# A change to a kernel

A Trainium2 kernel in raw Bass. Each change is traced through the code before it is run; then its result is given, and at the end why.

## The inputs

From the reference program:

~~~python
D_MODEL = 1024
BATCH = 1
SEQ = 512
DEPTH = 2
DEC_BATCH = 8
DEC_SEQ = 4
PAST_LEN = 512
PAGE_SIZE = 128
N_A_LAYERS = DEPTH // 2
N_B_LAYERS = DEPTH - N_A_LAYERS
D_FF = -(-8 * D_MODEL // (3 * 256)) * 256
CHUNK = 128
D_A = 2 * D_MODEL
A_GROUPS = 8
HEAD_DIM = 64
N_HEADS = D_MODEL // HEAD_DIM
N_KV_HEADS = 4
Q_PER_KV = N_HEADS // N_KV_HEADS
ROPE_DIM = HEAD_DIM // 4
ROPE_THETA = 500000.0
CMP_STRIDE = 16
CMP_LEN = 2 * CMP_STRIDE
SEL_BLOCK = 64
SEL_TOPK = 16
WINDOW = 512
Q_BLOCK = 128
N_BRANCH = 3
EPS = 1e-6
ATTN_SCALE = HEAD_DIM ** -0.5
kernel_name = 'yoco_gmlp_nsa_decode_step'
~~~

The reference program's inputs, by name, type and shape:

~~~text
x_prompt: float32 [1, 512, 1024]
x_sample: float32 [8, 4, 1024]
cache_kv_cmp: float32 [40, 128, 2, 4, 64]
cache_kv_slc: float32 [40, 128, 2, 4, 64]
state_kv_win: float32 [8, 512, 2, 4, 64]
page_table: int32 [8, 4]
norm_mix: float32 [2, 1024]
norm_ffn: float32 [2, 1024]
ffn_w_gate: float32 [2, 1024, 2816]
ffn_w_up: float32 [2, 1024, 2816]
ffn_w_down: float32 [2, 2816, 1024]
a_w_in: float32 [1, 1024, 4096]
a_ln_g: float32 [1, 2048]
a_ln_b: float32 [1, 2048]
a_w_spatial: float32 [1, 8, 128, 128]
a_b_spatial: float32 [1, 8, 128]
a_w_out: float32 [1, 2048, 1024]
kv_norm: float32 [1024]
kv_w: float32 [1024, 1536]
k_norm_cmp: float32 [64]
k_norm_slc: float32 [64]
k_norm_win: float32 [64]
cmp_pos_k: float32 [32, 64]
cmp_pos_v: float32 [32, 64]
cmp_w_k: float32 [32, 64, 64]
cmp_w_v: float32 [32, 64, 64]
b_w_in: float32 [1, 1024, 1072]
b_q_norm: float32 [1, 64]
b_w_out: float32 [1, 1024, 1024]
~~~

## The kernel

This version passes the check below. Parts that the changes do not touch are left out, as marked.

~~~python
import numpy as np
from contextlib import ExitStack
import concourse.bass as bass
from concourse import mybir
F32 = mybir.dt.float32
F32R = mybir.dt.float32r
I32 = mybir.dt.int32
ALU = mybir.AluOpType
ACT = mybir.ActivationFunctionType
AX = mybir.AxisListType
P = 128
D = 1024
KT = D // P
TP, NB, TS = 512, 8, 4
TD = NB * TS
T = TP + TD
HALF = T // 2
TT = TP // P + 1
PAD = TT * P - T
FF = 2816
DA = 2048
GA = 8
NH, NG, R, HD = 16, 4, 4, 64
NBR = 3
PAST, PAGE = 512, 128
PAGES = PAST // PAGE
NPOOL = 40
SUB, NCMP = 16, 31
NSEQ = 1 + NB
EPS = 1e-6
# ... lines 31 to 33 left out
CW = 256
QT = TP // P
TILE_B = T * 4
ACTB = KT * TILE_B + PAD * 4
A_BASE = 1152
A_RAW = A_BASE
A_WH = A_RAW + 2 * KT * CW * 4
A_WL = A_WH + 2 * KT * CW * 4
A_HT = A_WL + 2 * KT * CW * 4
A_P0 = A_HT + KT * TILE_B
A_P1 = A_P0 + 2 * ACTB
A_P2 = A_P1 + 2 * ACTB
A_V = A_P2 + 2 * KT * TILE_B
A_SG = A_V + TT * DA * 4
A_C = A_SG + 2 * TILE_B
C_ID, C_ONE, C_KEPT = 0, 128, 256
C_TRIL, C_BD, C_REP, C_EARLY = 0, 128, 160, 192
C_BONE, C_CAUS, C_CMP = 0, 128, 256
# ... lines 52 to 56 left out
C_LATE = C_HM + NH
# ... lines 58 to 60 left out
    late = np.zeros((P, C_LATE), np.float32)
# ... lines 62 to 77 left out
    row = np.arange(P)
# ... lines 79 to 94 left out
        self.eng, self.sem, self.n, self.turn = eng, sem, 0, 0
    def put(self, ins):
        ins.then_inc(self.sem, 1)
        self.n += 1
    def settle(self):
        self.eng.wait_ge(self.sem, self.turn + self.n)
# ... lines 101 to 104 left out
        self.turn, self.at = i * per, self.n + per
# ... lines 106 to 109 left out
class Plan:
# ... lines 111 to 115 left out
    def take(self, items, units, up=0):
        at = (self.item, self.unit, self.use, self.up)
        self.item += items
        self.unit += units
        self.use += units // 2
        self.up += up
        return at
def build_program(nc, x_prompt, x_sample, cache_kv_cmp, cache_kv_slc, state_kv_win, page_table,
# ... lines 124 to 131 left out
    def at(name, addr, shape, dt=F32):
        return nc.alloc_sbuf_tensor_at(name, shape, dt, offset=addr)
    def sem(name):
        return ctx.enter_context(nc.semaphore(name))
# ... lines 136 to 149 left out
    ptab = at("ptab", A_C + 1632, [1, NB * PAGES], I32)
    knc = at("knc", A_C + 1760, [P, 1])
    cbias = at("cbias", A_C + 1792, [P, 2])
    C_MS, C_RS, C_NIL = 48, 56, 64
    A_X = A_C + 1824
# ... lines 155 to 157 left out
    late = at("late", A_X, [P, C_LATE])
# ... lines 159 to 168 left out
    kvtok = at("kvtok", A_P2, [P, TT, NBR * 512])
    qTn = at("qTn", A_P2 + 30720, [P, KT, T])
    qTr = at("qTr", A_P2 + 30720 + KT * TILE_B, [P, KT, T])
    KTb = at("KTb", A_P2 + 30720 + 2 * KT * TILE_B, [P, 2, 2, PAST])
    knT = at("knT", A_P2 + 38912 + 2 * KT * TILE_B, [P, 2, 2, TD])
    assert A_P2 + 38912 + 2 * KT * TILE_B + 512 <= A_SG
    qtok = at("qtok", A_P0, [P, TT, D])
    gw = at("gw", A_P0 + 20480, [P, KT, 3 * NH])
    ksqt = at("ksqt", A_P0 + 22528, [P, TT, 512])
    qsqt = [at(f"qsqt{j}", A_V + 13312 + 5120 * j, [P, TT, CW]) for j in range(2)]
    gwh = at("gwh", A_V + 24576, [P, KT, 3 * NH], F32R)
    gwl = at("gwl", A_V + 26112, [P, KT, 3 * NH], F32R)
# ... lines 181 to 196 stand in the diff
    Qbd = at("Qbd", A_P1 + 23552, [P, 2, 2, NB, 64])
    PB = [at(f"PB{j}", A_P0 + 4224 * j, [P, 2 * PAST + 32]) for j in range(3)]
    PD = at("PD", A_P0, [P, 2 * (PAST + TD) + 32])
    PTd = at("PTd", A_P0 + 4608, [P, 8, P])
    PTn = at("PTn", A_P0 + 8704, [TD, 3, P])
    od = at("od", A_P0 + 10240, [P, 256])
    assert 3 * 4224 <= 20480 and A_P0 + 29696 + 2232 <= A_P1 and 23552 + 8192 <= 2 * ACTB
    slots = [at(f"cache{j}", a, [P, 2, PAGES, 512])
             for j, a in enumerate((A_WH, A_WL, A_RAW, A_P2 + 30720, A_P2 + 30720 + 16384, A_P2 + 8192))]
    ytok = [at(f"ytok{j}", A_P1 + 4096 * j, [P, D]) for j in range(2)]
    KTd = [KTb, at("KTd1", A_P2, [P, 2, 2, PAST])]
    gtmp = at("gtmp", A_SG + 2048, [P, NB // 2, NH, 3])
    PS = ctx.enter_context(nc.psum_tensor("PS", [P, 8, 512], F32))
    ident = cst[:, C_ID:C_ID + P]
    ones = cst[:, C_ONE:C_ONE + P]
    s_cst, s_misc, s_late = sem("consts_loaded"), sem("gmlp_loaded"), sem("late_loaded")
    s_ptab, s_gw, s_w2, s_ln = sem("page_table_loaded"), sem("gate_weights_loaded"), sem("compression_loaded"), sem("ln_loaded")
    s_x = [sem(f"x_tile{t}_loaded") for t in range(TT)]
    s_gain = sem("gains_loaded")
    v_var, v_scale, c_sq = sem("v_variance"), sem("v_scale_ready"), sem("cmp_deviation_act")
    loaded = [sem("raw0_loaded"), sem("raw1_loaded")]
    w_hi, w_ready = sem("weights_high_done"), sem("weights_split")
    halves = sem("psum_halves_done")
    free = [sem("psum_slot0_free"), sem("psum_slot1_free")]
# ... lines 221 to 228 left out
    dstep, astep = sem("vector_steps"), sem("scalar_steps")
    s_out = sem("outputs_stored")
    tok_done = sem("token_major_stored")
    gate_mm, gate_done = sem("gate_products"), sem("gates_done")
# ... lines 233 to 241 stand in the diff
    a_pt, a_ptd, a_pta, a_o, a_oh = (sem("probs_transposed"), sem("probsT_dve"), sem("probsT_act"),
                                     sem("heads_out"), sem("heads_stored"))
    q_bd, g_sel, g_d = sem("sample_queries"), sem("sample_gate_rows"), sem("sample_gates")
    kv_load = [sem(f"sample_cache{j}") for j in range(6)]
# ... lines 246 to 253 left out
    at_v = plan.take(8, 8)
    at_mix = [plan.take(4, 8, up=8) for c in range(2)]
    at_mixd = [plan.take(4, 4) for c in range(2)]
    THIRDS = [8, 8, 6]
    FFN_ORDER = [("up", 0), ("up", 1), ("down", 0), ("up", 2), ("down", 1), ("down", 2)]
    def take_ffn():
        got = {}
        for kind, c in FFN_ORDER:
            got[kind, c] = plan.take(THIRDS[c], THIRDS[c], up=THIRDS[c]) if kind == "up" else plan.take(4, 4)
        return got
    at_ffn = [take_ffn()]
    at_kv = plan.take(6, 6)
    at_q = plan.take(4, 4)
    at_wo = plan.take(4, 4)
    at_ffn.append(take_ffn())
# ... lines 269 to 274 stand in the diff
    T_END = TK + 2 * TQ
    OUTS = 16 * (NB + 1 + 5 + NB)
    def pair_of(c):
        return (act1, act2)[c % 2]
    def psum_u(ps, mt):
        return PS[:, 4 * ps + 2 * mt:4 * ps + 2 * mt + 2, 0:HALF]
    def cols(x, c, n=1):
        return x[:, bass.ds(c, n), :] if not isinstance(c, int) else x[:, c:c + n, :]
    block = ctx.enter_context(nc.Block())
    @block.sync
    def _(sp):
        def load_item(rs, n, src_lo, src_hi, kn=KT):
            sp.wait_ge(w_ready, n + 1)
# ... lines 288 to 294 left out
        def segment(at, w, turns, c0=0, r0=0, kn=KT, w_b=None):
            item = at[0]
            with sp.Fori(0, turns) as i:
                for s in range(2):
                    if w_b is None:
                        c = sp.snap(c0 + (2 * i + s) * CW)
                        src = block_of(w, r0, kn, c)
                    else:
                        c = sp.snap(c0 + i * CW)
                        src = block_of((w, w_b)[s], r0, kn, c)
# ... lines 305 to 317 left out
        for j, g in enumerate((a_ln_g, a_ln_b)):
            sp.dma_start(ln_gb[:, j, :], g.to_broadcast([P, DA])).then_inc(s_ln, 16)
# ... lines 320 to 322 left out
        sp.dma_start(ptab[:, :], page_table.rearrange("(o b) g -> o (b g)", o=1)).then_inc(s_ptab, 16)
        for b in range(NB):
            sp.dma_start(kv_win_sample[b, 0:PAST - TS], state_kv_win[b, TS:PAST]).then_inc(s_out, 16)
# ... lines 326 to 328 left out
        sp.dma_start(a_v_sample[0].rearrange("b t d -> (b t) d"), vt[0:TD, QT, :]).then_inc(s_out, 16)
# ... lines 330 to 332 left out
        sp.dma_start(late[:, :], c_late).then_inc(s_late, 16)
        for j, g in enumerate((b_q_norm[0], k_norm_slc, k_norm_win)):
            sp.dma_start(hgain[:, j, :], g.rearrange("(o d) -> o d", o=1).to_broadcast([P, HD])).then_inc(s_late, 16)
        for g2 in range(2):
            sp.dma_start(knc[64 * g2:64 * g2 + 64, :], k_norm_cmp.rearrange("(d o) -> d o", o=1)).then_inc(s_late, 16)
        ffn(0)
        segment(at_kv, kv_w, 3)
        segment(at_q, b_w_in[0], 2)
# ... lines 341 to 348 stand in the diff
            sp.dma_start(dst[0].rearrange("(t p) a g d -> p t (a g d)", p=P),
                         kvtok[:, 0:QT, 512 * br:512 * br + 512]).then_inc(s_out, 16)
            if dst_s is not None:
                sp.dma_start(dst_s.rearrange("b t a g d -> (b t) (a g d)"),
                             kvtok[0:TD, QT, 512 * br:512 * br + 512]).then_inc(s_out, 16)
        for b in range(NB):
            sp.dma_start(kv_win_sample[b, PAST - TS:PAST].rearrange("t a g d -> t (a g d)"),
                         kvtok[TS * b:TS * b + TS, QT, 1024:1536]).then_inc(s_out, 16)
# ... lines 357 to 381 stand in the diff
        sp.wait_ge(s_out, OUTS)
        for b in range(3, 6):
            sample(b)
        sp.wait_ge(d_o, 1)
        for b in range(6, NB):
            sample(b)
        sp.wait_ge(d_o, 2)
        with sp.Fori(0, 2) as i:
            for s in range(2):
                c = sp.snap((2 * i + s) * CW)
                n = sp.snap(at_wo[0] + 2 * i + s)
                sp.wait_ge(w_ready, n + 1)
                v = b_w_out[0][:, bass.ds(c, CW)].rearrange("(p g r d) n -> p g d r n", p=2, g=2, r=R)
                for g2 in range(2):
                    for p in range(2):
                        sp.dma_start(raw[64 * g2:64 * g2 + 64, s, R * p:R * p + R, :], v[p, g2]).then_inc(loaded[s], 16)
        ffn(1)
        for t in range(TT):
# ... lines 400 to 402 left out
            dst = y_prompt[0, t * P:(t + 1) * P, :] if t < QT else y_sample.rearrange("b t d -> (b t) d")
            sp.dma_start(dst, ytok[t % 2][0:m, :]).then_inc(y_st[t % 2], 16)
        sp.wait_ge(y_st[0], 48)
        sp.wait_ge(y_st[1], 32)
        sp.wait_ge(s_out, OUTS)
    @block.tensor
    def _(pe):
        def item_a(rs, ps, n, use, X, kn=KT, fresh=None):
            xh, xl = X
            def products(mt, k):
                for W, Xp, last in ((wh, xh, False), (wh, xl, False), (wl, xh, True)):
                    for h in range(2):
                        mm = pe.matmul(PS[:, 4 * ps + 2 * mt + h, 0:HALF], W[:, rs, k, mt * P:mt * P + P],
# ... lines 416 to 431 left out
        def item_b(rs, ps, n, use, X, kn=KT, fresh=None):
            xh, xl = X
            def products(t, k):
                a = k * T + t * P
                for Xp, W in ((xh, wh), (xh, wl), (xl, wh)):
                    mm = pe.matmul(PS[:, 4 * ps + t // 2, t % 2 * CW:t % 2 * CW + CW], Xp[:, a:a + P], W[:, rs, k, :],
# ... lines 438 to 440 left out
            if fresh is None:
                for t in range(TT):
                    if t in (0, QT):
                        pe.wait_ge(free[ps], 2 * use + (t == QT) + 1)
                    for k in range(KT):
                        mm = products(t, k)
                    if t in (QT - 1, QT):
                        mm.then_inc(halves, 1)
            else:
# ... lines 450 to 454 left out
                for t in range(1, TT, 2):
                    for k in range(KT):
                        mm = products(t, k)
                mm.then_inc(halves, 2)
        def segment(item, at, turns, X, kn=KT, fresh=None):
# ... lines 460 to 557 left out
        for h in range(2):
            for k in range(KT):
                for W, Xp, last in ((gwh, act1[0], False), (gwh, act1[1], False), (gwl, act1[0], True)):
                    mm = pe.matmul(PS[0:3 * NH, 5 * h, 0:HALF], W[:, k, :], Xp[:, k * T + h * HALF:k * T + h * HALF + HALF],
                                   start=(k == 0 and W is gwh and Xp is act1[0]), stop=(k == KT - 1 and last))
            mm.then_inc(gate_mm, 1)
        def t_bank(n):
            if n >= 4:
                pe.wait_ge((t_evd, t_eva)[n % 2], (n - 4) // 2 + 1)
# ... lines 567 to 569 left out
        for br in range(2):
            for p in range(2):
                bank = t_bank(n)
                c0 = 512 * (1 + br) + P * p
                for t in range(QT):
                    tr = pe.transpose(PS[:, bank, t * P:t * P + P], kvtok[:, t, c0:c0 + P], ident)
                tr.then_inc(t_done, 1)
                n += 1
        bank = t_bank(n)
        for br in range(2):
            for p in range(2):
                c0 = 512 * (1 + br) + P * p
                tr = pe.transpose(PS[:, bank, (2 * br + p) * TD:(2 * br + p + 1) * TD], kvtok[0:TD, QT, c0:c0 + P],
                                  ident[0:TD, 0:TD])
        tr.then_inc(t_done, 1)
        n += 1
        pe.wait_ge(gate_st, 2)
        for t in range(TT):
            m = P if t < QT else TD
            tr = pe.transpose(PS[0:m, 0, t * 48:t * 48 + 48], gT[:, t * P:t * P + m], ident[0:3 * NH, 0:3 * NH])
        tr.then_inc(gate_tr, 1)
        def turn_queries(t, p, bank):
            m = P if t < QT else TD
            for r in range(R):
                tr = pe.transpose(PS[:, bank, r * P:r * P + m], qtok[0:m, t, (R * p + r) * P:(R * p + r + 1) * P],
                                  ident[0:m, 0:m])
            tr.then_inc(t_done, 1)
        pe.wait_ge(s_late, 16 * 6)
        pe.wait_ge(gate_done, 2)
        for bp in range(NB // 2):
# ... lines 600 to 619 stand in the diff
            pe.wait_ge(k_done, 3 + i // 2)
# ... lines 621 to 676 stand in the diff
            return qt, g, r, g // 2, g % 2
        def scores(u):
            qt, g, r, p, g2 = unit(u)
            lo, hi = 64 * g2, 64 * g2 + 64
# ... lines 681 to 688 left out
            pe.matmul(PS[:, 4, 0:NCMP], qTn[lo:hi, R * p + r, q_cols], kcr[lo:hi, 0, p, :],
                      start=True, stop=True).then_inc(a_s, 1)
        def turn_probs(u):
            qt, g, r, p, g2 = unit(u)
            pe.wait_ge(a_p, 3 * u + 3)
            for br in range(2):
# ... lines 695 to 702 stand in the diff
        def weigh(u):
            qt, g, r, p, g2 = unit(u)
            out = PS[64 * g2:64 * g2 + 64, 7, P:2 * P]
            pe.wait_ge(a_ptd, 2 * u + 2)
            pe.wait_ge(a_pta, u + 1)
            for br in range(2):
                for kt in range(qt + 1):
                    c0 = 512 * (1 + br) + 256 + HD * g
                    pe.matmul(out, kvtok[:, kt, c0:c0 + HD], PTs[:, br, kt * P:kt * P + P],
                              start=(br == 0 and kt == 0), stop=False)
            pe.matmul(out, vc[:, 0, HD * g:HD * g + HD], PTc[:, :], start=False, stop=True).then_inc(a_o, 1)
        pe.wait_ge(t_evd, (TK + TQ + 1) // 2)
        pe.wait_ge(t_eva, (TK + TQ) // 2 + TQ)
        pe.wait_ge(n_done, 1)
        for i in range(UNITS + 3):
            if i < UNITS:
                scores(i)
            if i >= 3:
                weigh(i - 3)
# ... lines 722 to 728 stand in the diff
            for br in range(2):
                for p in range(2):
                    if b >= 1:
                        pe.wait_ge((d_kd, d_ka)[p], 2 * (b - 1) + br + 1)
                    for pg in range(PAGES):
                        tr = pe.transpose(PS[:, 2 * br + p, pg * P:pg * P + P], C[:, br, pg, P * p:P * p + P], ident)
                    tr.then_inc(d_tr, 1)
        def d_scores(b):
            bp, s = b // 2, b % 2
            rows = slice(64 * s, 64 * s + 64)
# ... lines 739 to 748 left out
            for p in range(2):
                mm = pe.matmul(PS[rows, 6, 2 * TD:2 * TD + NCMP], Qbd[:, 0, p, b, :], kcr[:, 1 + b, p, :],
                               start=(p == 0), stop=(p == 1))
            mm.then_inc(d_s, 1)
        def d_turn(bp):
            pe.wait_ge(d_p, 3 * bp + 3)
            for br in range(2):
                for pg in range(PAGES):
                    c0 = br * (PAST + TD) + pg * P
                    pe.transpose(PS[:, br, pg * P:pg * P + P], PD[:, c0:c0 + P], ident)
            for br in range(2):
                c0 = br * (PAST + TD) + PAST
                pe.transpose(PS[0:TD, 2, br * P:br * P + P], PD[:, c0:c0 + TD], ident)
            c0 = 2 * (PAST + TD)
            pe.transpose(PS[0:NCMP, 2, 2 * P:3 * P], PD[:, c0:c0 + NCMP], ident).then_inc(d_pt, 1)
        def d_weigh(bp):
# ... lines 765 to 768 left out
            for s in range(2):
                C = slots[(2 * bp + s) % len(slots)]
                rows = slice(64 * s, 64 * s + 64)
                out = PS[rows, 7, 0:256]
                for br in range(2):
# ... lines 774 to 776 left out
                    c0 = 512 * (1 + br) + 256
                    pe.matmul(out, PTn[:, br, rows], kvtok[0:TD, QT, c0:c0 + 256], start=False, stop=False)
                mm = pe.matmul(out, PTn[0:NCMP, 2, rows], vc[:, 1 + 2 * bp + s, :], start=False, stop=True)
            mm.then_inc(d_o, 1)
        def d_back(bp):
            pe.wait_ge(d_oe, bp + 1)
            for p in range(2):
                tr = pe.transpose(PS[:, 7, 256 + P * p:256 + P * p + P], od[:, P * p:P * p + P], ident)
# ... lines 785 to 803 left out
        segment(item_a, at_wo, 2, act0, fresh=-1)
# ... lines 805 to 845 left out
    def _(act):
# ... lines 847 to 851 left out
        def segment(at, turns, evac, tail=True):
# ... lines 853 to 965 left out
        for br in range(2):
            c0 = 512 * (1 + br)
            act.activation(ksqt[:, :, 256 * br:256 * br + 256], kvtok[:, :, c0:c0 + 256], ACT.Square).then_inc(k_sq, 1)
        act.wait_ge(k_ms, 1)
        act.activation(stats[:, 0:40], stats[:, 0:40], ACT.Sqrt).then_inc(k_sd, 1)
        act.wait_ge(s_gw, 16)
        act.activation(gwh[:, :, :], gw[:, :, :], ACT.Copy).then_inc(gw_hi, 1)
        for q in range(NG):
# ... lines 974 to 980 left out
            act.activation(qsqt[s][:, :, :].rearrange("p t (r d) -> p t r d", d=HD), query(q), ACT.Square).then_inc(k_sq, 1)
            act.wait_ge(k_ms, q + 2)
            r = stats[:, 20 * s:20 * s + 20]
            act.activation(r, r, ACT.Sqrt).then_inc(k_sd, 1)
        for h in range(2):
            act.wait_ge(gate_mm, h + 1)
            act.activation(gT[:, h * HALF:h * HALF + HALF], PS[0:3 * NH, 5 * h, 0:HALF], ACT.Copy).then_inc(gate_st, 1)
        def take(n):
            act.wait_ge(t_done, n + 1)
            dst, src = turned(n)
            act.activation(dst, src, ACT.Copy).then_inc(t_eva, 1)
        for n in range(1, TK, 2):
            take(n)
        act.wait_ge(gate_tr, 1)
        for a, b, m in ((0, QT, P), (QT, TT, TD)):
            act.activation(gates[0:m, a:b, :].rearrange("p t c -> p (t c)"), PS[0:m, 0, a * 48:b * 48],
# ... lines 997 to 1022 stand in the diff
            W = (qt + 1) * P
            act.wait_ge(a_mx, u + 1)
            if u >= 3:
                act.wait_ge(a_pt, u - 2)
            for j, (dst, src) in enumerate(((row[:, 2 * PAST:2 * PAST + NCMP], PS[:, 4, 0:NCMP]),
                                            (row[:, 0:W], PS[:, 2 * par, 0:W]),
                                            (row[:, PAST:PAST + W], PS[:, 2 * par + 1, 0:W]))):
                act.activation(dst, src, ACT.Exp, bias=small[:, par, 3 + j:4 + j], scale=SCALE,
                               accum_out=small[:, par, 6 + j:7 + j]).then_inc(a_ex, 1)
        def heads_out(u):
# ... lines 1033 to 1036 left out
            act.activation(oT[lo:lo + 64, R * (g // 2) + r, qt * P:qt * P + P], PS[lo:lo + 64, 7, P:2 * P],
                           ACT.Copy).then_inc(a_oh, 1)
        def probs_turned(u):
            W = (unit_of(u)[0] + 1) * P
            act.wait_ge(a_pt, u + 1)
            act.activation(PTs[:, 0, 0:W], PS[:, 5, 0:W], ACT.Copy).then_inc(a_pta, 1)
# ... lines 1043 to 1049 left out
        def d_keys(b):
            if b == 1:
                act.wait_ge(s_out, OUTS)
            for br in range(2):
                act.wait_ge(d_tr, 4 * b + 2 * br + 2)
                act.activation(KTd[b % 2][:, br, 1, :], PS[:, 2 * br + 1, :], ACT.Copy).then_inc(d_ka, 1)
        def d_exps(bp):
            act.wait_ge(d_mx, bp + 1)
            W = PAST + TD
# ... lines 1059 to 1099 left out
    def _(dve):
        link = Link(dve, dstep)
# ... lines 1102 to 1105 left out
        def segment(at, turns, evac, tail=True, steps=0):
# ... lines 1107 to 1278 left out
        def rope_products(x, H, t, at_):
            x1, x2, cos, sin, tmp = rope_parts(x, H, t, at_)
            for j, (a, b) in enumerate(((x1, cos), (x2, sin), (x2, cos), (x1, sin))):
                link.put(dve.tensor_tensor(tmp[j], a, b, ALU.mult))
        def rope_sums(x, H, t, at_):
            x1, x2, cos, sin, tmp = rope_parts(x, H, t, at_)
            link.put(dve.tensor_tensor(x1, tmp[0], tmp[1], ALU.subtract))
            link.put(dve.tensor_tensor(x2, tmp[2], tmp[3], ALU.add))
        def key(br):
            c0 = 512 * (1 + br)
# ... lines 1289 to 1297 left out
        dve.tensor_scalar(stats[:, 0:40], stats[:, 0:40], 1.0 / HD, EPS, ALU.mult, ALU.add).then_inc(k_ms, 1)
# ... lines 1299 to 1309 left out
        def take(n):
            dve.wait_ge(t_done, n + 1)
            dst, src = turned(n)
            dve.tensor_copy(dst, src).then_inc(t_evd, 1)
        dve.wait_ge(gw_hi, 1)
        dve.tensor_tensor(gwl[:, :, :], gw[:, :, :], gwh[:, :, :].bitcast(F32), ALU.subtract).then_inc(gw_lo, 1)
        for q in range(NG):
# ... lines 1317 to 1322 left out
            dve.tensor_scalar(r, r, 1.0 / HD, EPS, ALU.mult, ALU.add).then_inc(k_ms, 1)
# ... lines 1324 to 1326 left out
        for n in range(0, TK, 2):
            take(n)
        dve.wait_ge(g_sel, 1)
        link(dve.tensor_tensor(gtmp[:, :, :, :], PS[:, 5, 0:48 * (NB // 2)].rearrange("p (b h r) -> p b h r", b=NB // 2, h=NH),
# ... lines 1331 to 1361 stand in the diff
                for g2 in range(2):
                    g = 2 * p + g2
# ... lines 1364 to 1402 stand in the diff
            f = small[:, 1 - par, 9:12]
            S2 = PS[:, 2 * par:2 * par + 2, :]
            c = PS[:, 4, 0:NCMP]
            if new:
                dve.wait_ge(a_s, i + 1)
                d = S2[:, :, qt * P:qt * P + P]
                link.put(dve.tensor_tensor(d, d, late[:, C_CAUS:C_CAUS + P].unsqueeze(1).to_broadcast([P, 2, P]), ALU.add))
                link.put(dve.tensor_tensor(c, c, late[:, C_CMP + qt * NCMP:C_CMP + (qt + 1) * NCMP], ALU.add))
            if old:
                dve.wait_ge(a_ex, 3 * i)
                link.put(dve.tensor_scalar(f, small[:, 1 - par, 6:9], 1e-30, None, ALU.max))
            link.settle()
# ... lines 1415 to 1420 left out
            if new:
                dve.tensor_scalar(small[:, par, 3:6], small[:, par, 0:3], FLOOR, -SCALE, ALU.max, ALU.mult).then_inc(a_mx, 1)
            if old:
                u = i - 1
                t, h = unit_of(u)
                W = (t + 1) * P
                link(dve.tensor_tensor(f, f, gates[:, t, 3 * h:3 * h + 3], ALU.mult))
                for j, (c0, n) in enumerate(((2 * PAST, NCMP), (0, W), (PAST, W))):
                    v = PB[u % 3][:, c0:c0 + n]
                    dve.tensor_scalar(v, v, f[:, j:j + 1], None, ALU.mult).then_inc(a_p, 1)
            if i >= 2:
                u = i - 2
                W = (unit_of(u)[0] + 1) * P
                dve.wait_ge(a_pt, u + 1)
                dve.tensor_copy(PTs[:, 1, 0:W], PS[:, 6, 0:W]).then_inc(a_ptd, 1)
                dve.tensor_copy(PTc[:, :], PS[0:NCMP, 7, 0:P]).then_inc(a_ptd, 1)
        W = PAST + TD
# ... lines 1438 to 1521 left out
~~~

## The check

Each version is built for the chip and then run in the instruction-level simulator with its race detector on. The run must end, and the outputs must be finite and agree with the reference within bounds. A version can fail by a data race, a semaphore race, a deadlock, NaN or inf, wrong values, a read of memory that it has not written, or a refusal by the build. The simulator fills memory that was never written with NaN and refuses most reads of bytes that still belong to an earlier tile.

## Change 1, to the kernel above

~~~diff
--- before.py
+++ after.py
@@ -181,16 +181,15 @@
     gT = at("gT", A_V + 27648, [3 * NH, T])
     rt = at("rt", A_P0 + 32768, [P, 4, TT * NG * 8])
     assert 32768 + 16 * TT * NG * 8 <= 2 * ACTB
-    W2 = at("W2", A_WH, [P, 2, SUB, HD])
+    W2 = at("W2", A_WH, [P, 2, 8, P])
     posr = at("posr", A_SG, [SUB, 2, P])
-    posT = at("posT", A_SG + 1024, [P, 2, SUB])
-    cbuf = [at(f"cbuf{j}", A_WH + 8192 + 8192 * j, [P, PAGES, 512]) for j in range(2)]
-    T2 = at("T2", A_P1, [P, 2, NG, PAST])
+    crows = [at(f"crows{j}", a, [P, 4, PAGES, 256]) for j, a in enumerate((A_RAW, A_WL))]
+    rowsT = [at(f"rowsT{j}", A_P1 + 16384 * j, [P, NG, 4, 256]) for j in range(2)]
+    rowsP = [at(f"rowsP{j}", A_P1 + 16384 * j, [P, NG + 1, 256]) for j in range(2)]
     vc = at("vc", A_P0 + 20480, [NCMP, NSEQ, 256])
     kcr = at("kcr", A_P0 + 29696, [P, NSEQ, 2, NCMP])
-    vcr = at("vcr", A_P1 + 16384, [P, NSEQ, 2, NCMP])
-    ksq = at("ksq", A_P1 + 18688, [P, NSEQ, 2, NCMP])
-    krs = at("krs", A_P1 + 20992, [P, NSEQ, 2, NCMP])
+    later = [kvtok[0:64, j, 0:512] for j in range(2)]
+    ksq, krs, vcr = kvtok[:, 2, 0:248], kvtok[:, 2, 256:504], kvtok[:, 3, 0:248]
     oT = at("oT", A_P1, [P, KT, T])
     PTs = at("PTs", A_P1 + KT * TILE_B, [P, 2, PAST])
     PTc = at("PTc", A_P1 + KT * TILE_B + 4096, [NCMP, P])
@@ -233,9 +232,10 @@
     gw_hi, gw_lo, gate_st, gate_tr = sem("gate_weights_high"), sem("gate_weights_split"), sem("gates_stored"), sem("gates_turned")
     k_sq, k_ms, k_sd, k_done = sem("head_squares"), sem("head_means"), sem("head_deviations"), sem("heads_ready")
     t_done, t_evd, t_eva = sem("qk_transposed"), sem("qk_stored_dve"), sem("qk_stored_act")
-    c_load = [sem("cmp_cache0"), sem("cmp_cache1")]
-    c_tr, c_lo, c_up, c_mm, c_st = sem("cmp_transposed"), sem("cmp_lower"), sem("cmp_upper"), sem("cmp_products"), sem("cmp_stored")
-    c_ss, c_sd, c_fin = sem("cmp_position_products"), sem("cmp_positions_turned"), sem("cmp_bias_ready")
+    c_load = [[sem(f"cmp_cache{j}_{i}") for i in range(4)] for j in range(2)]
+    c_tr, c_eva, c_evd, c_mm, c_st = (sem("cmp_transposed"), sem("cmp_rows_act"), sem("cmp_rows_dve"),
+                                      sem("cmp_products"), sem("cmp_stored"))
+    c_ss, c_sd, c_bt = sem("cmp_positions_turned"), sem("cmp_positions_stored"), sem("cmp_second_halves")
     n_sq, n_sum, n_ms, n_done = sem("cmp_squares"), sem("cmp_square_sums"), sem("cmp_mean_squares"), sem("cmp_keys_ready")
     vc_tr, vc_done = sem("cmp_values_transposed"), sem("cmp_values_ready")
     a_s, a_mx, a_ex, a_p = sem("scores_done"), sem("row_maxima"), sem("exponentials"), sem("probs_scaled")
@@ -269,6 +269,18 @@
     ITEMS = plan.item
     BEFORE_NORM = [at_mixd[1], at_ffn[0]["down", 2], at_wo]
     UNITS = QT * NH
+    CUNITS = 6
+    CHUNK_AT, CHUNK_N = (0, 1, 5), (1, 4, 4)
+    def groups_of(y):
+        return [y] if y < 2 else list(range(4 * y - 6, 4 * y - 2))
+    def rows_of(y, i, g2, u):
+        m = groups_of(y)[i] % 2
+        x = rowsP[y][:, 0:NG, :] if y < 2 else rowsT[y % 2][:, :, i, :]
+        x = x.rearrange("p (a g) (n l) -> p g a n l", g=2, l=8)[64 * u:64 * u + 64, g2]
+        v = PS[64 * g2:64 * g2 + 64, 2 * m:2 * m + 2, :].rearrange("p a (n u l) -> p a n u l", u=2, l=8)
+        return x, v[:, :, :, u, :]
+    def chunk(x, y):
+        return x[:, CHUNK_AT[y // 2]:CHUNK_AT[y // 2] + CHUNK_N[y // 2], :, :]
     def unit_of(u):
         return u // NH, u % NH
     TK, TQ = 5, 2 * TT
@@ -341,8 +353,10 @@
         sp.wait_ge(halves, 2 * (at_kv[1] + 6))
         sp.dma_start(gw[:, :, :], b_w_in[0][:, D:D + 3 * NH].rearrange("(k p) n -> p k n", p=P)).then_inc(s_gw, 16)
         for j, w in enumerate((cmp_pos_k, cmp_pos_v)):
-            sp.dma_start(posr[:, j, :].rearrange("l (h d) -> l h d", h=2),
-                         w.rearrange("(h l) d -> l h d", h=2)).then_inc(s_w2, 16)
+            for h in range(2):
+                for u in range(2):
+                    l0 = 16 * h + 8 * u
+                    sp.dma_start(posr[8 * h:8 * h + 8, j, 64 * u:64 * u + 64], w[l0:l0 + 8]).then_inc(s_w2, 16)
         sp.wait_ge(k_done, 1)
         for dst, dst_s, br in ((kv_cmp_prompt, kv_cmp_sample, 0), (kv_slc_prompt, kv_slc_sample, 1),
                                (kv_win_prompt, None, 2)):
@@ -357,25 +371,32 @@
         sp.wait_ge(halves, 2 * (at_q[1] + 4))
         for j, w in enumerate((cmp_w_k, cmp_w_v)):
             for h in range(2):
-                sp.dma_start(W2[64 * h:64 * h + 64, j, :, :],
-                             w[SUB * h:SUB * h + SUB].rearrange("l d e -> d l e")).then_inc(s_w2, 16)
+                for u in range(2):
+                    l0 = 16 * h + 8 * u
+                    sp.dma_start(W2[64 * u:64 * u + 64, j, :, 64 * h:64 * h + 64],
+                                 w[l0:l0 + 8].rearrange("l d e -> d l e")).then_inc(s_w2, 16)
         def pages(dst, src, b, sem_):
             for pg in range(PAGES):
                 v = sp.value_load(ptab[0:1, b * PAGES + pg:b * PAGES + pg + 1], min_val=0, max_val=NPOOL - 1)
                 row = src.rearrange("n s a g d -> (n s) (a g d)")[bass.ds(v * PAGE, PAGE), :]
                 sp.dma_start(dst[:, pg, :], row).then_inc(sem_, 16)
         sp.wait_ge(s_ptab, 16)
-        for b in range(NB):
-            if b >= 2:
-                sp.wait_ge(c_tr, 4 * b)
-            pages(cbuf[b % 2], cache_kv_cmp, b, c_load[b % 2])
+        sp.wait_ge(w_ready, at_wo[0] + 2)
+        for y in range(2, CUNITS):
+            if y >= 4:
+                sp.wait_ge(c_tr, groups_of(y - 2)[-1] + 1)
+            for i in range(4):
+                b = y // 2 * 4 - 4 + i
+                for pg in range(PAGES):
+                    v = sp.value_load(ptab[0:1, b * PAGES + pg:b * PAGES + pg + 1], min_val=0, max_val=NPOOL - 1)
+                    row = cache_kv_cmp.rearrange("n s a g d -> (n s) (a g d)")[bass.ds(v * PAGE, PAGE), 256 * (y % 2):256 * (y % 2) + 256]
+                    sp.dma_start(crows[y % 2][:, i, pg, :], row).then_inc(c_load[y % 2][i], 16)
         def sample(b):
             j = b % len(slots)
             pages(slots[j][:, 0], cache_kv_slc, b, kv_load[j])
             sp.dma_start(slots[j][:, 1],
                          state_kv_win[b].rearrange("(g p) a h d -> p g (a h d)", p=PAGE)).then_inc(kv_load[j], 16)
-        sp.wait_ge(c_mm, 2 * NSEQ)
-        sp.wait_ge(w_ready, at_wo[0] + 2)
+        sp.wait_ge(c_mm, CUNITS)
         for b in range(3):
             sample(b)
         sp.wait_ge(a_o, UNITS)
@@ -600,20 +621,13 @@
             mm = pe.matmul(PS[:, 5, 48 * bp:48 * bp + 48], late[0:TD, C_SEL + bp * P:C_SEL + (bp + 1) * P],
                            gates[0:TD, QT, :], start=True, stop=True)
         mm.then_inc(g_sel, 1)
-        pe.wait_ge(s_w2, 16 * 6)
+        pe.wait_ge(s_w2, 16 * 8)
         for j in range(2):
             tr = pe.transpose(PS[:, 0, j * SUB:j * SUB + SUB], posr[:, j, :], ident[0:SUB, 0:SUB])
         tr.then_inc(c_ss, 1)
         pe.wait_ge(k_done, 2)
         for n in range(TK, TK + TQ):
             turn_queries((n - TK) // 2, (n - TK) % 2, t_bank(n))
-        pe.wait_ge(c_sd, 1)
-        for j in range(2):
-            for g2 in range(2):
-                for l in range(SUB):
-                    mm = pe.matmul(PS[64 * g2:64 * g2 + 64, 0, j:j + 1], W2[:, j, l, :], posT[:, j, l:l + 1],
-                                   start=(l == 0), stop=(l == SUB - 1))
-        mm.then_inc(c_ss, 1)
         pe.wait_ge(t_evd, (TK + TQ + 1) // 2)
         pe.wait_ge(t_eva, (TK + TQ) // 2)
         def turn_roped(i):
@@ -621,56 +635,62 @@
             if i >= 1:
                 pe.wait_ge(t_eva, (TK + TQ) // 2 + i)
             turn_queries(i // 2, i % 2, 6)
-        def cmp_finish(q):
-            pe.wait_ge(n_sq, q + 1)
-            if q >= 1:
-                pe.wait_ge(n_ms, q)
-                pe.wait_ge(vc_done, q)
-            pe.matmul(PS[:, 7, 0:2 * NCMP], late[:, C_BONE:C_BONE + P], ksq[:, q, :, :].rearrange("p a n -> p (a n)"),
-                      start=True, stop=True).then_inc(n_sum, 1)
-            pe.wait_ge(c_st, 2 * q + 2)
+        def cmp_turn(y, i):
+            m = groups_of(y)[i]
+            if y >= 2:
+                pe.wait_ge(c_load[y % 2][i], 16 * PAGES * (y // 2))
+            if m >= 2:
+                pe.wait_ge(c_eva, 2 * (m - 1))
+                pe.wait_ge(c_evd, 2 * (m - 1))
             for p in range(2):
-                tr = pe.transpose(PS[0:NCMP, 7, P + p * P:2 * P + p * P], vcr[:, q, p, :], ident)
-            tr.then_inc(vc_tr, 1)
-        def cmp_turn(x):
-            q, j = x // 2, x % 2
-            if q > 0 and j == 0:
-                pe.wait_ge(c_load[(q - 1) % 2], 16 * PAGES * ((q - 1) // 2 + 1))
-            for p in range(2):
-                m = 2 * x + p
-                if m >= 4:
-                    pe.wait_ge(c_lo, 2 * (m - 3))
-                    pe.wait_ge(c_up, 2 * (m - 3))
                 for pg in range(PAGES):
-                    c0 = 256 * j + P * p
-                    rows = kvtok[:, pg, c0:c0 + P] if q == 0 else cbuf[(q - 1) % 2][:, pg, c0:c0 + P]
-                    tr = pe.transpose(PS[:, m % 4, pg * P:pg * P + P], rows, ident)
-                tr.then_inc(c_tr, 1)
-        def cmp_mix(x):
-            j = x % 2
-            pe.wait_ge(c_lo, 4 * x + 4)
-            pe.wait_ge(c_up, 4 * x + 4)
-            if x >= 2:
-                pe.wait_ge(c_st, x - 1)
-            for l in range(SUB):
-                for g2 in range(2):
-                    rows = T2[:, j, g2:NG:2, l:l + SUB * (NCMP - 1) + 1:SUB]
-                    mm = pe.matmul(PS[64 * g2:64 * g2 + 64, 4 + x % 2, 0:2 * NCMP], W2[:, j, l, :], rows,
-                                   start=(l == 0), stop=(l == SUB - 1))
+                    c0 = 256 * y + P * p
+                    rows = kvtok[:, pg, c0:c0 + P] if y < 2 else crows[y % 2][:, i, pg, P * p:P * p + P]
+                    tr = pe.transpose(PS[:, 2 * (m % 2) + p, pg * P:pg * P + P], rows, ident)
+            tr.then_inc(c_tr, 1)
+        def cmp_mix(y):
+            last = groups_of(y)[-1]
+            pe.wait_ge(c_eva, 2 * last + 2)
+            pe.wait_ge(c_evd, 2 * last + 2)
+            if y >= 2:
+                pe.wait_ge(c_st, 4 * (y - 1))
+            x = (rowsP[y][:, :, :] if y < 2 else rowsT[y % 2][:, :, :, :].rearrange("p g s c -> p (g s) c"))
+            x = x.rearrange("p x (n l) -> p x n l", l=8)
+            n = 32 * (NG + 1 if y < 2 else 4 * NG)
+            for l in range(8):
+                mm = pe.matmul(PS[:, 4 + y % 2, 0:n], W2[:, y % 2, l, :], x[:, :, :, l], start=(l == 0), stop=(l == 7))
+                if l % 2 == 1 and y + 1 < CUNITS and l // 2 < len(groups_of(y + 1)):
+                    cmp_turn(y + 1, l // 2)
             mm.then_inc(c_mm, 1)
-        pe.wait_ge(c_fin, 1)
-        cmp_turn(0)
-        for x in range(2 * NSEQ):
-            if x + 1 < 2 * NSEQ:
-                cmp_turn(x + 1)
-            if x == 1:
-                pe.wait_ge(g_d, 1)
-            if x >= 2 and x % 2 == 0:
-                cmp_finish(x // 2 - 1)
-            if 4 <= x < 4 + TQ:
-                turn_roped(x - 4)
-            cmp_mix(x)
-        cmp_finish(NSEQ - 1)
+        def cmp_finish(y):
+            c = y // 2
+            n = 2 * NCMP * CHUNK_N[c]
+            if y % 2 == 0:
+                pe.wait_ge(n_sq, c + 1)
+                if c >= 1:
+                    pe.wait_ge(vc_done, 2 * c - 1)
+                pe.matmul(PS[:, 7, 0:n], late[:, C_BONE:C_BONE + P], ksq[:, 0:n], start=True, stop=True).then_inc(n_sum, 1)
+            else:
+                pe.wait_ge(n_ms, c + 1)
+                pe.wait_ge(c_st, 4 * y + 4)
+                for k in range(0, CHUNK_N[c], 2):
+                    if k:
+                        pe.wait_ge(vc_done, 2 * c)
+                    for i in range(2 * k, 2 * min(k + 2, CHUNK_N[c])):
+                        tr = pe.transpose(PS[0:NCMP, 7, P * (i - 2 * k):P * (i - 2 * k) + P], vcr[:, NCMP * i:NCMP * i + NCMP], ident)
+                    tr.then_inc(vc_tr, 1)
+        pe.wait_ge(s_w2, 16 * 16)
+        pe.wait_ge(c_sd, 2)
+        pe.wait_ge(g_d, 1)
+        cmp_turn(0, 0)
+        for y in range(CUNITS):
+            cmp_mix(y)
+            if y >= 1:
+                cmp_finish(y - 1)
+            if y < TT:
+                turn_roped(2 * y)
+                turn_roped(2 * y + 1)
+        cmp_finish(CUNITS - 1)
         def unit(u):
             qt, h = unit_of(u)
             g, r = h // R, h % R
@@ -695,8 +715,8 @@
                 for kt in range(qt + 1):
                     pe.transpose(PS[:, 5 + br, kt * P:kt * P + P], PB[u % 3][:, br * PAST + kt * P:br * PAST + kt * P + P], ident)
             if u == 0:
-                pe.wait_ge(n_ms, NSEQ)
-                pe.wait_ge(vc_done, NSEQ)
+                pe.wait_ge(n_ms, 3)
+                pe.wait_ge(vc_done, 5)
             if u >= 1:
                 pe.wait_ge(a_oh, u)
             pe.transpose(PS[0:NCMP, 7, 0:P], PB[u % 3][:, 2 * PAST:2 * PAST + NCMP], ident).then_inc(a_pt, 1)
@@ -722,7 +742,7 @@
             if 2 <= i < UNITS + 2:
                 turn_probs(i - 2)
         pe.wait_ge(q_bd, 8)
-        pe.wait_ge(n_done, NSEQ)
+        pe.wait_ge(n_done, 3)
         def d_keys(b):
             C = slots[b % len(slots)]
             pe.wait_ge(kv_load[b % len(slots)], 16 * (PAGES + 1) * (b // len(slots) + 1))
@@ -997,26 +1017,44 @@
                            ACT.Sigmoid).then_inc(gate_done, 1)
         for n in range(TK, TK + TQ, 2):
             take(n)
-        def lower(x):
-            for m in (2 * x, 2 * x + 1):
+        def cmp_rows(y):
+            for i, m in enumerate(groups_of(y)):
                 act.wait_ge(c_tr, m + 1)
-                two = T2[:, x % 2, 2 * (m % 2), :]
-                act.activation(two[0:64, :], PS[0:64, m % 4, :], ACT.Copy).then_inc(c_lo, 1)
-                act.activation(two[64:P, 0:PAST - SUB], PS[0:64, m % 4, SUB:PAST], ACT.Copy).then_inc(c_lo, 1)
-        def cmp_finish(q):
-            act.wait_ge(n_ms, q + 1)
-            act.activation(krs[:, q, :, :], krs[:, q, :, :], ACT.Sqrt).then_inc(c_sq, 1)
-            act.wait_ge(vc_tr, q + 1)
-            act.activation(vc[:, q, :], PS[0:NCMP, 7, P:3 * P], ACT.Copy).then_inc(vc_done, 1)
-        lower(0)
-        for x in range(2 * NSEQ):
-            if x + 1 < 2 * NSEQ:
-                lower(x + 1)
-            if x >= 2 and x % 2 == 0:
-                cmp_finish(x // 2 - 1)
-            if 4 <= x < 4 + TQ:
-                take(TK + TQ + x - 4)
-        cmp_finish(NSEQ - 1)
+                if y >= 2:
+                    act.wait_ge(c_mm, y - 1)
+                for u in range(2):
+                    dst, src = rows_of(y, i, 0, u)
+                    act.activation(dst, src, ACT.Copy).then_inc(c_eva, 1)
+        def cmp_second(y):
+            n = 32 * (NG + 1 if y < 2 else 4 * NG)
+            act.wait_ge(c_mm, y + 1)
+            if y >= 2:
+                act.wait_ge(c_st, 4 * (y - 1))
+            act.activation(later[y % 2][:, 0:n], PS[64:P, 4 + y % 2, 0:n], ACT.Copy).then_inc(c_bt, 1)
+        def cmp_finish(y):
+            c = y // 2
+            n = CHUNK_N[c]
+            if y % 2 == 0:
+                act.wait_ge(n_ms, c + 1)
+                act.activation(krs[:, 0:2 * NCMP * n], krs[:, 0:2 * NCMP * n], ACT.Sqrt).then_inc(c_sq, 1)
+            else:
+                for k in range(0, n, 2):
+                    w = min(2, n - k)
+                    act.wait_ge(vc_tr, 2 * c + k // 2 if c else 1)
+                    act.activation(vc[:, CHUNK_AT[c] + k:CHUNK_AT[c] + k + w, :].rearrange("n s e -> n (s e)"),
+                                   PS[0:NCMP, 7, 0:256 * w], ACT.Copy).then_inc(vc_done, 1)
+        act.wait_ge(s_out, OUTS)
+        cmp_rows(0)
+        for y in range(CUNITS):
+            if y + 1 < CUNITS:
+                cmp_rows(y + 1)
+            cmp_second(y)
+            if y >= 1:
+                cmp_finish(y - 1)
+            if y < TT:
+                take(TK + TQ + 2 * y)
+                take(TK + TQ + 2 * y + 1)
+        cmp_finish(CUNITS - 1)
         def exps(u):
             qt, par = unit_of(u)[0], u % 2
             row = PB[u % 3]
@@ -1331,31 +1369,56 @@
                                late[:, C_HM:C_HM + NH].unsqueeze(1).unsqueeze(3).to_broadcast([P, NB // 2, NH, 3]), ALU.mult))
         dve.tensor_reduce(gd[:, :, :], gtmp[:, :, :, :].rearrange("p b h r -> p b r h"), AX.X, ALU.add).then_inc(g_d, 1)
         dve.wait_ge(c_ss, 1)
-        dve.tensor_copy(posT[:, :, :].rearrange("p j l -> p (j l)"), PS[:, 0, 0:2 * SUB]).then_inc(c_sd, 1)
+        for j in range(2):
+            link.put(dve.memset(rowsP[j][:, NG, :], 0.0))
+        link.settle()
+        for j in range(2):
+            dve.tensor_copy(rowsP[j][:, NG, 0:SUB], PS[:, 0, j * SUB:j * SUB + SUB]).then_inc(c_sd, 1)
         for n in range(TK + 1, TK + TQ, 2):
             take(n)
-        dve.wait_ge(c_ss, 2)
-        dve.tensor_copy(cbias[:, :], PS[:, 0, 0:2]).then_inc(c_fin, 1)
-        dve.wait_ge(c_fin, 1)
-        def upper(x):
+        def cmp_rows(y):
+            for i, m in enumerate(groups_of(y)):
+                dve.wait_ge(c_tr, m + 1)
+                if y >= 2:
+                    dve.wait_ge(c_mm, y - 1)
+                for u in range(2):
+                    dst, src = rows_of(y, i, 1, u)
+                    dve.tensor_copy(dst, src).then_inc(c_evd, 1)
+        def cmp_join(y):
+            c, j = y // 2, y % 2
+            n = CHUNK_N[c]
+            dve.wait_ge(c_bt, y + 1)
+            if y < 2:
+                link(dve.tensor_tensor(cbias[0:64, j:j + 1], PS[0:64, 4 + j, 32 * NG:32 * NG + 1],
+                                       later[j][:, 32 * NG + 1:32 * NG + 2], ALU.add))
+            if c and j:
+                dve.wait_ge(vc_tr, 2 * c - 1)
             for p in range(2):
-                m = 2 * x + p
-                dve.wait_ge(c_tr, m + 1)
-                two = T2[:, x % 2, 2 * p + 1, :]
-                dve.tensor_copy(two[0:64, :], PS[64:P, m % 4, :]).then_inc(c_up, 1)
-                dve.tensor_copy(two[64:P, 0:PAST - SUB], PS[64:P, m % 4, SUB:PAST]).then_inc(c_up, 1)
+                for g2 in range(2):
+                    a = 32 * n * (2 * p + g2)
+                    first = PS[0:64, 4 + j, a:a + 32 * n].rearrange("p (s m) -> p s m", s=n)
+                    second = later[j][:, a:a + 32 * n].rearrange("p (s m) -> p s m", s=n)
+                    if j == 0:
+                        dst = chunk(kcr, y)[64 * g2:64 * g2 + 64, :, p, :]
+                    else:
+                        dst = vcr[64 * g2:64 * g2 + 64, 0:2 * NCMP * n].rearrange("q (s a m) -> q s a m", s=n, a=2)[:, :, p, :]
+                    dve.scalar_tensor_tensor(out=dst, in0=first[:, :, 0:NCMP], scalar=cbias[0:64, j:j + 1],
+                                             in1=second[:, :, 1:NCMP + 1], op0=ALU.add, op1=ALU.add).then_inc(c_st, 1)
+            if j == 0:
+                k = chunk(kcr, y).rearrange("p s a m -> p (s a m)")
+                dve.wait_ge(c_st, 4 * y + 4)
+                dve.tensor_tensor(ksq[:, 0:2 * NCMP * n], k, k, ALU.mult).then_inc(n_sq, 1)
+        def cmp_norm(y):
+            c = y // 2
+            n = 2 * NCMP * CHUNK_N[c]
+            k, r = chunk(kcr, y).rearrange("p s a m -> p (s a m)"), krs[:, 0:n]
+            dve.wait_ge(n_sum, c + 1)
+            dve.tensor_scalar(r, PS[:, 7, 0:n], 1.0 / HD, EPS, ALU.mult, ALU.add).then_inc(n_ms, 1)
+            dve.wait_ge(c_sq, c + 1)
+            link(dve.reciprocal(r, r))
+            dve.scalar_tensor_tensor(out=k, in0=k, scalar=knc[:, :], in1=r, op0=ALU.mult, op1=ALU.mult).then_inc(n_done, 1)
         def rows(t):
             return qtok[:, t, :].rearrange("p (h d) -> p h d", d=HD)
-        def cmp_mean(q):
-            dve.wait_ge(n_sum, q + 1)
-            dve.wait_ge(vc_tr, q + 1)
-            dve.tensor_scalar(krs[:, q, :, :].rearrange("p a n -> p (a n)"), PS[:, 7, 0:2 * NCMP], 1.0 / HD, EPS,
-                              ALU.mult, ALU.add).then_inc(n_ms, 1)
-        def cmp_norm(q):
-            dve.wait_ge(c_sq, q + 1)
-            k, r = kcr[:, q, :, :], krs[:, q, :, :]
-            link(dve.reciprocal(r, r))
-            dve.scalar_tensor_tensor(out=k, in0=k, scalar=knc[:, :], in1=r, op0=ALU.mult, op1=ALU.mult).then_inc(n_done, 1)
         def sample_queries(kind):
             q = (qTn, qTr)[kind]
             for p in range(2):
@@ -1364,39 +1427,28 @@
                     dst = Qbd[64 * g2:64 * g2 + 64, kind, p, :, 16 * g:16 * g + 16].rearrange("q b (r t) -> q b r t", r=R)
                     src = q[64 * g2:64 * g2 + 64, R * p:R * p + R, TP:T].rearrange("q r (b t) -> q b r t", b=NB)
                     dve.tensor_copy(dst, src).then_inc(q_bd, 1)
-        upper(0)
-        for x in range(2 * NSEQ):
-            if x + 1 < 2 * NSEQ:
-                upper(x + 1)
-            if x >= 2 and x % 2 == 0:
-                cmp_mean(x // 2 - 1)
-            t = (x - 1) // 2
-            if 1 <= x <= 2 * TT and x % 2 == 1:
-                dve.wait_ge(t_done, TK + 2 * t + 2)
-                rope_products(rows(t), NH, t, 0)
-            elif 1 <= x <= 2 * TT:
+        dve.wait_ge(s_out, OUTS)
+        cmp_rows(0)
+        for y in range(CUNITS):
+            if y + 1 < CUNITS:
+                cmp_rows(y + 1)
+            if y < TT:
+                if y == 0:
+                    dve.wait_ge(t_done, TK + TQ)
+                rope_products(rows(y), NH, y, 0)
                 link.settle()
-                rope_sums(rows(t), NH, t, 0)
+                rope_sums(rows(y), NH, y, 0)
                 link.settle()
                 dve.memset(small[:, 1, 2:3], 0.0).then_inc(k_done, 1)
-            dve.wait_ge(c_mm, x + 1)
-            q = x // 2
-            dst = (kcr, vcr)[x % 2][:, q, :, :].rearrange("p a n -> p (a n)")
-            dve.tensor_scalar(dst, PS[:, 4 + x % 2, 0:2 * NCMP], cbias[:, x % 2:x % 2 + 1], None, ALU.add).then_inc(c_st, 1)
-            if x % 2 == 0:
-                dve.wait_ge(c_st, x + 1)
-                dve.tensor_tensor(ksq[:, q, :, :], kcr[:, q, :, :], kcr[:, q, :, :], ALU.mult).then_inc(n_sq, 1)
-                if x >= 2:
-                    cmp_norm(q - 1)
-            if x == 4 + TQ:
-                link(dve.memset(Qbd[:, :, :, :, :], 0.0))
-                sample_queries(0)
-            if x == 5 + TQ:
-                dve.wait_ge(t_evd, (TK + TQ + 1) // 2)
-                dve.wait_ge(t_eva, (TK + TQ) // 2 + TQ)
-                sample_queries(1)
-        cmp_mean(NSEQ - 1)
-        cmp_norm(NSEQ - 1)
+            cmp_join(y)
+            if y >= 1 and y % 2 == 1:
+                cmp_norm(y - 1)
+        dve.wait_ge(c_mm, CUNITS)
+        link(dve.memset(Qbd[:, :, :, :, :], 0.0))
+        sample_queries(0)
+        dve.wait_ge(t_evd, (TK + TQ + 1) // 2)
+        dve.wait_ge(t_eva, (TK + TQ) // 2 + TQ)
+        sample_queries(1)
         for i in range(UNITS + 2):
             new, old, par = i < UNITS, 1 <= i <= UNITS, i % 2
             qt = unit_of(i)[0]
~~~

### Trace

1. The diff in order.
   - Buffers: `W2` is reshaped to [P,2,8,P]; `T2`, `cbuf` and `posT` go. New are `crows` (A_RAW, A_WL), `rowsT`/`rowsP` (A_P1), and `later`, `ksq`, `krs`, `vcr` inside `kvtok` columns 0:512.
   - Semaphores: `c_load` becomes 2x4, `c_eva`/`c_evd`/`c_bt` are new, and `c_ss`/`c_sd` mean something else.
   - Helpers: `groups_of`, `rows_of`, `chunk`.
   - Sync: 8 `posr` DMAs and 8 `W2` DMAs on `s_w2`; half-page loads; `w_ready` wait moved up.
   - Tensor: `s_w2` waits of 16*8 and 16*16, new turn/mix/finish over banks 0-3, 4-5, 7.
   - Scalar and Vector: row copies, second halves, join, norm, `Qbd` moved last.

2. Spaces. TILE_B=2176, ACTB=17792, and A_P1 has 35584 bytes. `rowsT` is 4*4*256*4=16384 each, ending at 32768. `rowsP` is 5120 at 0 and 16384. `crows` is 4*4*256*4=16384, exactly a raw or wl region. `W2` is 8192 in A_WH. `ksq` takes 248 floats, `krs` 256:504, `vcr` 248, all within the 512 compression columns. These fit.

3. Do `kvtok` overwrites hit live data? Scalar and Vector both `wait_ge(s_out, OUTS)`, the full 352, so the stores have finished. `later[0]` is written after `c_mm` >= 1; `cmp_turn(1, 0)` is issued at l=1 of mix 0, ahead of the incrementing matmul, and matmuls complete in program order. `ksq`, `krs` and `vcr` follow `c_bt`. `weigh` reads columns from 768 up. Closed.

4. Is A_P1 free at the `rowsP` memset? Vector waits `c_ss` >= 1, whose transpose follows the gate products that read `act1` on the same queue. The memset settles before the position copies; Tensor waits `c_sd` >= 2. `Qbd` (23552..31744) overlaps `rowsT[1]`, and is cleared after `c_mm` >= 6.

5. Raw and wl reuse. `crows` loads follow the full q `halves` wait and `w_ready` at `at_wo[0] + 2`, the threshold previously used before filling the same addresses. y=4 waits `c_tr` >= 6, after groups 2..5. `c_load[0][i]` is waited at 64, then 128, and the second round cannot issue before the first was consumed. No mixing of increments there.

6. Groups: y=0:[0], 1:[1], 2:[2..5], 3:[6..9], 4:[10..13], 5:[14..17]. Bank pair m%2: m=2 waits both evacuation counts >= 2, which are m=0's two copies; m=17 waits 32, i.e. through m=15. Scalar reads partitions 0-63 and Vector 64-127, different quadrants. `rowsT[0]` at y=2 waits `c_mm` >= 1; at y=5 `rowsT[1]` waits 4. Sound.

7. Arithmetic. Row partition 64u+d, column 8n+l holds token 16n+8u+l; `W2` partition 64u+d, column 64h+e holds weight 16h+8u+l. Output partition 64h+e, column 32x+n is half h of stride block n. Join adds first[0:31], second[1:32] and the bias. Positions: `posr` row 8h+l turns into column 8h+l, so column 128 carries h=0 and 129 of the upper half carries h=1; `cbias` adds exactly those. For y>=2, x=4g+s gives a=128*head. `chunk` covers 0, 1..4, 5..8. Values are right.

8. Operands. Join reads one PSUM tensor and one SBUF tensor, with both SBUF inputs at partition 0. Mix output is at most 512 columns, one bank. `vc` transposes fill at most 4*128=512 columns of bank 7. No GpSimd touches PSUM.

9. Counts at bank 7. `vc_tr` is 1, then 2,3, then 4,5; Scalar waits 1, 2, 3, 4, 5. `vc_done` waits: c=1 even 1, odd k=2 2; c=2 even 3, odd k=2 4; attention 5. `n_ms` reaches 3 and `n_done` 3. Bank 4/5 reuse at y=2 waits `c_st` >= 4 and at y=5 >= 16, the joins of 0 and 3. Match.

10. Could the queues lock? PE mix 1 turns m=4 after `c_eva` >= 6; Scalar reaches `cmp_rows(2)` after taking roped 0 and 1, issued by PE before mix 1. PE finish 0 follows mix 1, Vector norm 0 follows join 1, and Scalar's `n_ms` wait follows `cmp_second(1)`. At y=4, finish 3 waits `n_ms` >= 2 from norm 2 at Vector y=3, whose `n_sum` came from finish 2 after mix 3. At the end, join 5 waits `vc_tr` >= 3, from finish 3. No cycle. `turn_roped(9)` needs `k_done` >= 7, and five ropes on top of 2 give it.

11. `c_mm` is attached to the l=7 matmul after `cmp_turn(y + 1, 3)` was emitted, so it does not cover those transposes. They read only `crows` for y+1 >= 2, whose reload for y=4 and y=5 goes by `c_tr`; the sample caches take its place after `c_mm` >= 6, and mix 5's matmul follows all these transposes. Harmless.

12. `s_w2` counting. Formerly six DMAs and one wait at 16*6, the whole total. Now `posr` gives 8 DMAs = 128 and `W2` 8 more = 256. Tensor first does `pe.wait_ge(s_w2, 16 * 8)` and reads `posr`, later `pe.wait_ge(s_w2, 16 * 16)`. Can `W2` increments be part of the first 128? The sync queue issues `posr`, then waits `k_done` >= 1, issues stores, waits `halves` at `at_q[1] + 4`, then issues `W2`. Neither wait depends on `posr` having landed: `k_done` comes from key heads, `halves` from q products. Tensor's `s_w2` wait comes after the q products, so nothing holds `W2` back until it is passed either.

13. Does the shared issuing queue order them? The Trainium skill's page on DMA says completion is not FIFO per issuing engine, and that two in-flight DMAs sharing one semaphore let a later one's early engine increments fill an intermediate count. An 8-row `posr` DMA uses few engines, with the remainder posted immediately; a `W2` piece with 64 partitions uses 16. So 128 can be reached with a `posr` piece still outstanding. No printed line closes this; the final 256 wait comes after the `posr` transposes.

14. Forecast. Rows, banks, counts and values hold. The fault is the partial-count wait on `s_w2`, which increments of two different batches can meet; it is structural on every build, even if simulated time usually has `posr` landed long before. The remaining doubt is whether the detector credits same-queue DMAs with order. The expected first failure is a semaphore race at the 16*8 wait.

Verdict before the run: it fails with a semaphore race (chance of passing: 27 in 100).

### Result

The version failed with a semaphore race.

~~~text
SemaphoreRace: PE (I-6923) waits for semaphore $105 compression_loaded >= 128, which can be met by SP (I-634) (incremented it to 16), SP (I-635) (incremented it to 32), SP (I-636) (incremented it to 48), SP (I-637) (incremented it to 64), SP (I-638) (incremented it to 80), SP (I-639) (incremented it to 96), SP (I-640) (incremented it to 112), SP (I-641) (incremented it to 128) and also by SP (I-657) (incremented it to 144), SP (I-658) (incremented it to 160), SP (I-659) (incremented it to 176), SP (I-660) (incremented it to 192), SP (I-661) (incremented it to 208), SP (I-662) (incremented it to 224), SP (I-663) (incremented it to 240), SP (I-664) (incremented it to 256): on hardware the wait may pass after either.
~~~

## Trying a fix

Steps 12 and 13 found this fault: PE's wait for 128 on compression_loaded counts SP (I-634) to SP (I-641), the `posr` pieces, while SP (I-657) to SP (I-664), the `W2` pieces, can supply increments too. The repair orders the second batch after the first.

~~~diff
--- before.py
+++ after.py
@@ -370,4 +370,5 @@
                          kvtok[TS * b:TS * b + TS, QT, 1024:1536]).then_inc(s_out, 16)
         sp.wait_ge(halves, 2 * (at_q[1] + 4))
+        sp.wait_ge(s_w2, 16 * 8)
         for j, w in enumerate((cmp_w_k, cmp_w_v)):
             for h in range(2):
~~~

The sync queue now issues no `W2` piece before all eight `posr` pieces have raised `s_w2` to 128, so the later eight increments follow those that the tensor wait counts. The final wait for 256 still covers every piece. The added wait depends only on DMAs already issued, so it should close no cycle. The remaining risk is a second fault behind this one, in the new row buffers or their reuse; the traced counts and spaces agree. Chance of passing: 83 in 100.

The patched version passed the check.

The run confirms that `sp.wait_ge(s_w2, 16 * 8)` ahead of the `W2` loop removes the race and that no other fault stops the program in the simulator; the patched version was not run on a chip. It cures the fault: no `W2` increment can come before this added wait has passed, and so none before the eight `posr` increments. It gives up the overlap of outstanding `posr` pieces with the `W2` loads. A semaphore for `posr` alone would also do.

## Why change 1 failed

A wait for at least a count is safe when every increment that it does not count is ordered after the wait, or after the increments that it counts; that is the rule of the simulator's race detector. On a chip the basis is step 13's skill page, and `posr` could be transposed stale and give a wrong `cbias`. Such a run is not shown. Before the change, the only printed wait took the full total, `16 * 6`, which left no increment uncounted.

The trace in hindsight. Steps 12 and 13 decided it and hold. The result settles step 14's doubt: the detector did not take the increments of these DMAs as ordered by their shared issuing queue. Step 12's placement of the wait after the q products, and step 4's account of what A_P1 held before, rest partly on left-out lines.

To carry over. When a wait counts only some of a semaphore's increments, check whether each other increment is ordered after that wait or after the increments that it counts; if one is ordered after neither and the wait can also be met with it in place of a counted one, the count does not identify the intended increments, even when all come from DMAs of one issuing queue.
